# A change to a kernel

A Trainium2 kernel in raw Bass. Each change is traced through the code before it is run; then its result is given, and at the end why.

## The inputs

From the reference program:

~~~python
D_MODEL = 1024
BATCH = 1
SEQ = 512
DEPTH = 4
N_MIXERS = 3
N_FOX_LAYERS = (DEPTH + 2) // 3
N_GLA_LAYERS = (DEPTH + 1) // 3
N_GDN_LAYERS = DEPTH // 3
RMS_EPS = 1e-6
FOX_HEADS = 8
FOX_HEAD_DIM = D_MODEL // FOX_HEADS
FOX_WIDTH = FOX_HEADS * FOX_HEAD_DIM
FOX_BLOCK = 128
FOX_FGATE_BIAS = 3.0
FOX_IN_DIM = 4 * FOX_WIDTH + FOX_HEADS
GLA_HEADS = 4
GLA_KEY_DIM = D_MODEL // 2 // GLA_HEADS
GLA_VAL_DIM = D_MODEL // GLA_HEADS
GLA_WIDTH = GLA_HEADS * GLA_VAL_DIM
GLA_RANK = 16
GLA_TAU = 16.0
GLA_CHUNK = 64
GLA_IN_DIM = 2 * GLA_HEADS * GLA_KEY_DIM + 2 * GLA_WIDTH + GLA_RANK
GDN_QK_HEADS = 4
GDN_V_HEADS = 8
GDN_HEAD_DIM = D_MODEL // GDN_V_HEADS
GDN_WIDTH = GDN_V_HEADS * GDN_HEAD_DIM
GDN_CONV = 4
GDN_CHUNK = 64
GDN_CONV_DIM = 2 * GDN_QK_HEADS * GDN_HEAD_DIM + GDN_WIDTH
GDN_IN_DIM = GDN_CONV_DIM + GDN_WIDTH + 2 * GDN_V_HEADS
DEPTH_2 = 2
CHUNK = 64
Q_BLOCK = 128
N_MIXERS_2 = 2
ATTN_HEADS = 8
ATTN_HEAD_DIM = 64
ROPE_DIM = ATTN_HEAD_DIM // 4
def setup_inputs(seed=0):
    out = dict(first_inputs(seed))
    for name, value in second_inputs(seed + 1).items():
        if name != "x":
            out[name + "_2"] = value
    return out
def setup_inputs(seed=0):
    import zlib
    import numpy as np
    out = dict(_drawn_inputs(seed))
    spreads = {}
    factors = {'fox_q_gain': 8.0,
     'fox_k_gain': 8.0,
     'gla_o_gain': 3.705,
     'gdn_o_gain': 5.068,
     'attn_lambda_q1_2': 171.264,
     'attn_lambda_q2_2': 8.0,
     'attn_lambda_k2_2': 8.0,
     'attn_subln_g_2': 126.862,
     'attn_lambda_k1_2': 8.0}
    for name, (base, spread) in spreads.items():
        noise = np.random.default_rng([zlib.crc32(name.encode()), seed]).standard_normal(out[name].shape)
        drawn = base * np.exp(spread * noise) if base else spread * noise
        out[name] = jnp.asarray(drawn.astype(out[name].dtype))
    for name, factor in factors.items():
        out[name] = (out[name] * factor).astype(out[name].dtype)
    return out
~~~

## The kernel

This version passes the check below. Parts that the changes do not touch are left out, as marked.

~~~python
from contextlib import ExitStack
import concourse.bass as bass
import numpy as np
from concourse import mybir
F32 = mybir.dt.float32
F32R = mybir.dt.float32r
BF16 = mybir.dt.bfloat16
ALU = mybir.AluOpType
ACT = mybir.ActivationFunctionType
AX = mybir.AxisListType.X
P = 128
SEQ = 512
D = 1024
TT = SEQ // P
# ... lines 15 to 22 left out
GDN_QK = 4
GDN_V = 8
ATTN_HEADS = 8
CHUNK = 64
RMS_EPS = 1e-6
LN_EPS = 1e-5
ALPHA = 4 ** 0.25
NEG = -1e30
LAM_INIT = 0.8 - 0.6
# ... lines 32 to 44 stand in the diff
def head_piece(n):
    if n < 24:
        return 3 + n // 8, n // 2 % 4, n % 2
    return None
# ... lines 49 to 52 left out
SCORE_BANKS = ((0, 1), (2, 3), (4, 7))
OUT_BATCHES = (slice(24), slice(24, 28), slice(28, 32))
OTHER = (slice(CHUNK, P), slice(CHUNK))
# ... lines 56 to 68 left out
        for tt in range(TT):
# ... lines 70 to 75 left out
def lane(tt, g):
    return 2 * (tt % 2) + g
def rotary_tables():
# ... lines 79 to 81 left out
    table = np.zeros((2, P, SEQ), np.float32)
    table[0] = 1.0
    for c in range(0, P, P // 2):
        for m, sign in enumerate((-1.0, 1.0)):
            table[0, c + half * m:c + half * m + half] = np.cos(angle)
            table[1, c + half * m:c + half * m + half] = sign * np.sin(angle)
    return table
def block_masks():
    row, col = np.arange(P)[:, None], np.arange(P)[None, :]
# ... lines 91 to 97 stand in the diff
    at = dict(pair=0, full=0, filled=0, act=0, dve=0, gated=0, small=0, loads=0, rms=0, roots=0,
              squares=0, norms=0, added=0, ln=0, mixer={})
    def stage(kind, pairs=0, panels=0, full=0, filled=0, act=0, dve=0, gated=0,
              small=0, loads=0, rms=0, roots=0, squares=0, norms=0, added=0, ln=0, **more):
# ... lines 102 to 105 left out
        before = stages[-1] if stages else None
# ... lines 107 to 112 left out
        earlier = [s["norm"] for s in stages if "norm" in s]
# ... lines 114 to 136 left out
    def project(weights, layer, col, panels, rows, by, to, gated=0, sides=()):
# ... lines 138 to 180 left out
def six_mixer_stack(nc, t, out):
# ... lines 182 to 184 left out
    with ctx:
# ... lines 186 to 195 left out
        buf_a = sb("A", 96, [P, 8, SEQ])
# ... lines 197 to 257 left out
        wq = [sb(f"w_and_queries_{m}", (112, 80)[m], [P, GDN_V, 4, CHUNK]) for m in range(2)]
        k_dec = [heads(f"keys_decayed_{m}", (124, 92)[m]) for m in range(2)]
        qk_dec = [narrow(f"scores_decayed_{m}", 120 + 2 * m) for m in range(2)]
        solve_tiles = [[(heads if n == "solve_3" else narrow)(f"{n}_{parity}", at + offset) for n, offset in (
            ("cross_blocks", 0), ("inverse_transposed", 2), ("solve_1", 4), ("solve_2", 6), ("solve_3", 8), ("solve_4", 12))]
            for parity, at in enumerate((160, 64))]
        delta_state = heads("delta_state", 184)
        v_new = heads("values_new", 188)
# ... lines 266 to 272 stand in the diff
        out_norms = sb("gdn_out_norms", 198.75, [P, 4, 32])
        out_squares = sb("gdn_out_squares", 199.25, [P, P])
        selector = sb("row_selector", 192, [P, 16, P])
# ... lines 276 to 294 left out
        bank = [ctx.enter_context(nc.psum_tensor(f"bank{n}", [P, SEQ], F32)) for n in range(8)]
        def sem(name):
            return ctx.enter_context(nc.semaphore(name))
# ... lines 298 to 314 left out
        dve_step = sem("dve_own_step")
# ... lines 316 to 344 left out
        gdn = {n: sem("gdn_" + n) for n in (
            "silu", "rows", "turned", "logits", "logs", "g", "sums", "columns", "exps", "factors", "spread", "qk_ready", "keys_full",
            "keys_rows", "z_taken", "values_full", "values_rows", "selector", "out_squares", "out_means", "out_roots", "out_normed", "out_turned")}
        solve = {n: [sem(f"gdn_{n}_{q}") for q in range(4)] for n in (
# ... lines 349 to 352 left out
        def four_own(q):
            return bank[q][:, 0:4 * CHUNK].rearrange("p (a n) -> p a n", n=CHUNK)
        recur = {n: [sem(f"gdn_{n}_{g}") for g in range(2)] for n in (
            "ws", "v_new", "update", "state", "out_full", "out_free")}
        def solved(eng, g, tt, n, also=("act", "dve")):
            for name, steps in (("act", ACT_STEPS), ("dve", DVE_STEPS)):
                if n in steps and name in also:
                    eng.wait_ge(solve[name][lane(tt, g)], len(steps) * (tt // 2) + steps.index(n) + 1)
# ... lines 361 to 411 left out
        block = ctx.enter_context(nc.Block())
        @block.sync
        def _(sp):
            for tt in range(TT):
                sp.dma_start(x[:, tt], t["x"][0, tt * P:tt * P + P]).then_inc(x_loaded[tt], 16)
            def load_slot(pair, odd, parts):
                if not (isinstance(pair, int) and pair == 0):
                    sp.wait_ge(w_split, 8 * pair - 4 + 4 * odd)
                for dst, src in parts:
                    sp.dma_start(raw[:, odd][dst], src).then_inc(w_loaded[odd], 16)
            for st in stages:
# ... lines 423 to 457 left out
                if st["kind"] == "ffn_up":
                    half = COLS // 2
                    ws = [t[n][st["layer"]].rearrange("(kt p) n -> p kt n", p=P) for n in ("ffn_w_gate_2", "ffn_w_up_2")]
# ... lines 461 to 522 left out
        def _(pe):
# ... lines 524 to 563 left out
            def panel(pair, four, hi, lo, rows, wait_set, begin=dict, between=None, after_ln=False, turned=0):
                halves = 2 if between else 1
# ... lines 566 to 733 left out
            for st in stages:
# ... lines 735 to 742 left out
                if kind == "join":
# ... lines 744 to 835 left out
                    by_pair = st["norm"] in ("ln1", "ln2") and not st["last"]
# ... lines 837 to 1019 left out
                if kind == "gla":
# ... lines 1021 to 1046 left out
                    for tt in range(TT):
# ... lines 1048 to 1058 left out
                        for half in range(2):
# ... lines 1060 to 1063 left out
                            for h in range(GLA_HEADS if c else 0):
                                for m in range(2):
                                    at = (h % 2) * 256 + m * P + CHUNK * half
                                    ins = pe.matmul(bank[4 + h // 2][:, at:at + CHUNK],
# ... lines 1068 to 1070 left out
                                                    skip_group_check=True)
# ... lines 1072 to 1093 left out
                if kind == "gdn":
# ... lines 1095 to 1134 left out
                    def build(tt, g):
# ... lines 1136 to 1141 left out
                        ins.then_inc(solve["full"][lane(tt, g)], 1)
                    def products(tt, g):
                        pe.wait_ge(solve["decays"][lane(tt, g)], 3 * (tt // 2) + 2)
                        for m in range(2):
                            for i in range(2):
                                for c in range(2):
                                    at = slice(tt * P + CHUNK * c, tt * P + CHUNK * c + CHUNK)
                                    right = buf_a[:, (0 if m else GDN_QK) + 2 * g + i, at]
                                    ins = pe.matmul(bank[lane(tt, g)][halves[c], (2 * m + i) * CHUNK:(2 * m + i + 1) * CHUNK],
                                                    buf_a[:, GDN_QK + 2 * g + i, at], right, start=True, stop=True)
                        ins.then_inc(solve["full"][lane(tt, g)], 1)
                    def step(tt, g, n, left, right, flip=False):
                        if n > 1:
# ... lines 1155 to 1165 stand in the diff
                        for crossed in range(2):
                            if crossed:
                                crossings[0] += 1
                                ins.then_inc(first_quadrants, 1)
                                pe.wait_ge(first_quadrants, crossings[0])
                            for i in range(4):
                                for c, rows in enumerate(halves):
                                    d = halves[1 - c if crossed else c]
                                    at = i * P + CHUNK * c
                                    ins = pe.matmul(bank[lane(tt, g)][d, at:at + CHUNK], keys[rows, 4 * g + i, d],
                                                    solved_by[rows, 4 * g + i], start=True, stop=True)
                        ins.then_inc(solve["full"][lane(tt, g)], 1)
                    def solve_step(tt, g, n):
                        cross, inverse, x1, x2, x3, x4 = own_chunk(tt % 2)
# ... lines 1180 to 1182 left out
                        if n == 1:
                            pe.wait_ge(solve["prepared"][lane(tt, g)], 5 * (tt // 2) + 3)
# ... lines 1185 to 1216 left out
                        if n == 13:
                            step(tt, g, n, inverse, None, True)
                        if n == 14:
                            after(12)
                            step(tt, g, n, x3, x2)
                        if n == 15:
                            after(13, 14)
                            step(tt, g, n, x4, x2)
                        if n == 16:
# ... lines 1226 to 1233 stand in the diff
                        if c == 0:
                            pe.wait_ge(gdn["selector"], 1)
# ... lines 1236 to 1247 stand in the diff
                        pe.wait_ge(recur["v_new"][g], c + 1)
                        if c < 2 * TT - 1:
                            for i in range(4):
                                ins = pe.matmul(bank[6 + g][:, i * P:i * P + P], k_dec[tt % 2][rows, 4 * g + i],
                                                v_new[rows, 4 * g + i], start=True, stop=True)
                            ins.then_inc(recur["update"][g], 1)
                        for i in range(4):
                            ins = pe.matmul(bank[4 + g][OTHER[c % 2], i * P:i * P + P],
                                            qk_dec[tt % 2][rows, 4 * g + i, 0:CHUNK], v_new[rows, 4 * g + i], start=False,
                                            stop=i == 3, skip_group_check=True)
                        ins.then_inc(recur["out_full"][g], 1)
                    parts = list(GATE_PARTS)
                    for tt, g, turn in staggered():
                        if (tt, turn) == (1, 0):
                            pe.wait_ge(gdn["z_taken"], KT)
                        if turn == 0:
                            build(tt, g)
                        if turn == 1:
# ... lines 1266 to 1271 stand in the diff
                        for c, odd, k in parts[:PARTS_A_TIME]:
                            if odd == k == 0:
                                pe.wait_ge(gdn["z_taken"], c - 1)
                            piece(st["pair"] + c // 4, c % 4, odd, bank[2 + c % 2], False, k)
# ... lines 1276 to 1278 left out
        @block.scalar
        def _(act):
            steps = [0]
            def link(ins):
                steps[0] += 1
                ins.then_inc(act_step, 1)
                act.wait_ge(act_step, steps[0])
# ... lines 1286 to 1294 left out
            def load_vectors(st):
                if st["gated"]:
                    act.wait_ge(gated_low, st["gated"])
                for dst, src in prep_loads(st):
                    with nc.allow_non_contiguous_dma(reason="a few kilobytes of small vectors"):
                        act.dma_start(dst, src).then_inc(mixer_loaded, 16)
            def weights_high(pair, odd):
# ... lines 1302 to 1305 left out
                act.activation(w_hi[:, odd], raw[:, odd], ACT.Copy).then_inc(w_high, 1)
            def high(st, h):
# ... lines 1308 to 1311 left out
                act.activation(g_hi[:, h], gated_tile(st, h)[:], ACT.Copy).then_inc(gated_high, 1)
# ... lines 1313 to 1315 left out
            def inverse_root(st, norm, n_rows):
# ... lines 1317 to 1319 left out
                act.activation(y, y, ACT.Exp, scale=-0.5).then_inc(root_out, 1)
            def square_tiles(st, tiles, base=0, norm=0):
                squares = scratch(st, norm)["squares"]
                for k, src in enumerate(tiles):
# ... lines 1324 to 1328 left out
                    act.activation(o, src, ACT.Square).then_inc(squares_done, 1)
# ... lines 1330 to 1336 left out
            def side(st, name):
                for h in (int(name[-1]), int(name[-1]) + 1) if name.startswith("gla gates") else ():
                    act.wait_ge(gla["abs"], h + 1)
                    link(act.activation(gate_abs[:, h % 2], gate_abs[:, h % 2], ACT.Exp, scale=-1.0))
                    act.activation(gate_abs[:, h % 2], gate_abs[:, h % 2], ACT.Ln, bias=1.0).then_inc(gla["log"], 1)
                    act.wait_ge(gla["sums"], h + 1)
                    act.activation(decayed[:, h], gate_log[:, h % 2], ACT.Exp, scale=1 / 16.0)\
                        .then_inc(gla["decays"], 1)
                    act.activation(grown[:, h], gate_log[:, h % 2], ACT.Exp, scale=-1 / 16.0)\
# ... lines 1346 to 1353 stand in the diff
                    act.wait_ge(gdn["columns"], 1)
                    act.activation(small[:, 4], small[:, 2], ACT.Exp).then_inc(gdn["exps"], 1)
                    act.activation(small[:, 3], small[:, 3], ACT.Exp).then_inc(gdn["exps"], 1)
# ... lines 1357 to 1359 left out
            for st in stages:
                kind, nth = st["kind"], st["nth"]
                if kind in ("fill", "join"):
# ... lines 1363 to 1402 left out
                    def standardise(tt):
                        act.wait_ge(row_factors, st["ln"] + tt + 1)
                        act.activation(x[:, tt], x[:, tt], ACT.Identity, bias=soft[:, 8 + tt:9 + tt],
                                       scale=stat[:, 8 + tt:9 + tt]).then_inc(rows_ready, 1)
                    def scale_and_high(p, g):
# ... lines 1408 to 1414 left out
                        for k in range(4):
                            kt = 4 * g + k
                            ins = act.activation(work[:, kt], bank[4 * p + kt // 2][:, (kt % 2) * 2 * P:(kt % 2 + 1) * 2 * P],
                                                 ACT.Identity, bias=norm_cols[:, 1, kt:kt + 1],
                                                 scale=norm_cols[:, 0, kt:kt + 1])
# ... lines 1420 to 1485 left out
                if kind == "ffn_up":
                    def up(j, four, first=False):
# ... lines 1488 to 1493 left out
                        for m in range(2):
# ... lines 1495 to 1497 left out
                            act.activation(o, hidden[:, m], ACT.Copy).then_inc(h_high, 1)
# ... lines 1499 to 1502 left out
                if kind == "fox":
# ... lines 1504 to 1516 left out
                    def exponentials(n):
# ... lines 1518 to 1522 left out
                        act.activation(fox_probs[:, n % 2, 0:keys], bank[2 + n % 3][:, 0:keys], ACT.Exp,
                                       bias=soft[:, n % 4:n % 4 + 1], accum_out=soft[:, 4 + n % 4:5 + n % 4])\
# ... lines 1525 to 1586 left out
                if kind == "attn":
                    act.wait_ge(diff["lam_in"], 1)
                    act.activation(lam_work[:, 0:2], lam_work[:, 0:2], ACT.Exp).then_inc(diff["lam_out"], 1)
# ... lines 1590 to 1593 left out
                    def take_head(p, pos):
# ... lines 1595 to 1598 left out
                        src = bank[pos] if p == 2 else bank[(4, 7)[pos % 2]]
                        act.activation(rotary_in[:], src[:], ACT.Copy).then_inc(diff["copied"], 1)
                    def pair_exponentials(n):
                        i = n % TT
                        keys = (i + 1) * P
                        for c in range(2):
# ... lines 1605 to 1608 left out
                            src = bank[SCORE_BANKS[score_slot(n)][c]]
                            act.activation(pair_probs[:, n % 2, c, 0:keys], src[:, 0:keys], ACT.Exp,
                                           bias=soft[:, k:k + 1], accum_out=soft[:, 6 + k:7 + k])\
# ... lines 1612 to 1619 left out
                    def take_out(h):
                        act.wait_ge(diff["weighed"], TT * h + TT)
                        act.activation(buf_d[:, h], bank[5][:], ACT.Copy).then_inc(diff["out_taken"], 1)
# ... lines 1623 to 1666 left out
                if kind == "gla":
# ... lines 1668 to 1672 left out
                    for tt in range(TT):
# ... lines 1674 to 1676 left out
                        act.activation(k_rows[:, tt], bank[4 + tt % 2][:], ACT.Copy).then_inc(gla["keys_rows"], 1)
# ... lines 1678 to 1704 left out
                if kind == "gdn":
# ... lines 1706 to 1719 left out
                    for tt in range(TT):
                        act.wait_ge(gdn["keys_full"], tt + 1)
                        act.activation(key_rows[:, tt], bank[6 + tt % 2][:], ACT.Copy).then_inc(gdn["keys_rows"], 1)
                    def decays(tt, g):
                        s, four, u = solve["decays"][lane(tt, g)], slice(4 * g, 4 * g + 4), tt // 2
                        cross, inverse, x1, x2, _, x4 = own_chunk(tt % 2)
                        x3 = solve_tiles[tt % 2][4]
                        act.wait_ge(solve["prepared"][lane(tt, g)], 5 * u + 1)
                        act.activation(x2[:, four], x2[:, four], ACT.Exp, scale=-1.0).then_inc(s, 1)
                        act.activation(x3[:, four], bank[lane(tt, g)][:].rearrange("p (a n) -> p a n", n=P), ACT.Exp)\
                            .then_inc(s, 1)
                        act.wait_ge(solve["prepared"][lane(tt, g)], 5 * u + 2)
                        o = qk_dec[tt % 2][:, four, 0:CHUNK]
                        act.activation(o, o, ACT.Exp).then_inc(s, 1)
                    def take_step(tt, g, n):
                        four = slice(4 * g, 4 * g + 4)
                        act.wait_ge(solve["full"][lane(tt, g)], n_full * (tt // 2) + 2 + n)
                        if n == 2:
                            act.wait_ge(solve["prepared"][lane(tt, g)], 5 * (tt // 2) + 4)
                        cross, inverse, x1, x2, x3, x4 = own_chunk(tt % 2)
                        dst = {1: x2, 2: x3, 3: x4, 5: x1, 6: x2, 8: x3, 10: x4, 11: x1, 12: x3, 13: x4, 15: x1}
                        if n == 16:
                            act.activation(wq[tt % 2][:, four, 0::3],
                                           bank[lane(tt, g)][:].rearrange("p (a c n) -> p a c n", c=2, n=CHUNK), ACT.Copy)\
                                .then_inc(solve["act"][lane(tt, g)], 1)
# ... lines 1745 to 1750 stand in the diff
                        act.activation(u_rows[rows, tt, 4 * g:4 * g + 4],
                                       bank[4 + g][OTHER[c % 2]].rearrange("p (a n) -> p a n", n=P), ACT.Copy)\
                            .then_inc(recur["out_free"][g], 1)
                    def square_out(tt, g, i):
                        act.wait_ge(recur["out_free"][g], 2 * tt + 2)
# ... lines 1756 to 1758 left out
                        act.activation(out_squares[:], u_rows[:, tt, 4 * g + i], ACT.Square, accum_out=out_norms[:, 0, n:n + 1])\
                            .then_inc(gdn["out_squares"], 1)
                    def out_root(k):
                        u, y = [out_norms[:, m, OUT_BATCHES[k]] for m in (0, 1)]
                        act.wait_ge(gdn["out_means"], k + 1)
                        link(act.activation(y, u, ACT.Ln))
                        act.activation(y, y, ACT.Exp, scale=-0.5).then_inc(gdn["out_roots"], 1)
                    finished = [c for c, odd, k in GATE_PARTS for _ in range(odd == 1 and k == HALF - 1)]
                    at_entry = [-(-GATE_PARTS.index((c, 1, HALF - 1)) // PARTS_A_TIME) for c in finished]
                    for entry, (tt, g, turn) in enumerate(staggered()):
                        if turn == 0:
# ... lines 1770 to 1775 stand in the diff
                            square_out(tt, g, SQUARE_TURNS.index(turn))
                        if entry in at_entry:
                            c = finished[at_entry.index(entry)]
                            wait_bank(act, st, c // 4, c % 4)
                            act.activation(buf_d[:, c], bank[2 + c % 2][:], ACT.Copy).then_inc(gdn["z_taken"], 1)
                        if (tt, g, turn) == (TT - 1, 1, BUILD_TURNS):
# ... lines 1782 to 1796 left out
        def _(dve):
            steps = [0]
            def link(ins):
                steps[0] += 1
                ins.then_inc(dve_step, 1)
                dve.wait_ge(dve_step, steps[0])
            def low(st, h):
                dve.wait_ge(gated_high, st["gated"] + h + 1)
                dve.tensor_tensor(g_lo[:, h], gated_tile(st, h)[:], g_hi[:, h].bitcast(F32), ALU.subtract).then_inc(gated_low, 1)
# ... lines 1806 to 1814 left out
            def norm_rows(st, src, n_rows, count, eps, norm=0, base=0, n_squares=16):
                dve.wait_ge(squares_used, st["squares"] + base + n_squares)
                u, y, t = [scratch(st, norm)[n][0:n_rows] for n in ("mean_squares", "reciprocals", "newton")]
                dve.tensor_scalar(u, src[0:n_rows], 1.0 / count, eps, ALU.mult, ALU.add).then_inc(root_in, 1)
# ... lines 1819 to 1829 left out
            def prep(st):
                dve.wait_ge(mixer_loaded, 16 * st["loads"])
                n = {"fox": FOX_HEADS, "gla": GLA_RANK, "gdn": 2 * GDN_V}.get(st["layer_kind"])
                if n:
                    link(dve.memset(s_pair[:].bitcast(F32), 0.0))
                    link(dve.tensor_copy(s_pair[:, :, 0:n], s_raw[:, :, 0:n]))
                    dve.tensor_tensor(s_pair[:, :, 32:32 + n], s_raw[:, :, 0:n], s_pair[:, :, 0:n].bitcast(F32),
                                      ALU.subtract).then_inc(small_split, 1)
# ... lines 1838 to 1852 left out
            def side(st, name, four):
                last = bank[4 * four + 3]
                if name.endswith("logits"):
                    n = {"gla": GLA_RANK, "gdn": 2 * GDN_V}[name.split()[0]]
                    dve.wait_ge(small_full, st["small"])
# ... lines 1858 to 1866 left out
                for h in (int(name[-1]), int(name[-1]) + 1) if name.startswith("gla gates") else ():
                    x_, a_ = gate_log[:, h % 2], gate_abs[:, h % 2]
                    dve.wait_ge(gla["gates"], h + 1)
                    if h >= 2:
                        dve.wait_ge(gla["decays"], 2 * h - 2)
# ... lines 1872 to 1876 left out
                    link(dve.tensor_tensor(a_, x_, a_, ALU.subtract))
                    dve.tensor_tensor_scan(x_, resets[:], a_, 0.0, ALU.mult, ALU.add).then_inc(gla["sums"], 1)
                if name == "gdn turned":
                    a, b = [last[:, 0:64].rearrange("p (t m n) -> p m t n", t=TT, m=2)[:, m] for m in range(2)]
# ... lines 1881 to 1893 stand in the diff
                    link(dve.tensor_copy(small[:, 2], columns[:, 0:32]))
                    link(dve.tensor_copy(cum_rows[0:GDN_V], last[0:GDN_V]))
# ... lines 1896 to 1902 stand in the diff
                kind, nth = st["kind"], st["nth"]
                if kind in ("fill", "join"):
                    norm, nth_fill = st["norm"], st["filled"] // 8
# ... lines 1906 to 1945 left out
                    def transposed_low(tt):
                        if st["last"]:
                            return
                        for n in (2 * tt, 2 * tt + 1):
# ... lines 1950 to 1952 left out
                            dve.tensor_tensor(xt_lo[at], bank[n][:].rearrange("p (k n) -> p k n", k=4),
                                              xt_hi[at].bitcast(F32), ALU.subtract).then_inc(dve_freed, 1)
# ... lines 1955 to 2041 left out
                if kind == "project":
# ... lines 2043 to 2047 left out
                    for j in range(st["panels"]):
                        if j < len(st.get("sides", ())) and st["sides"][j]:
                            side(st, st["sides"][j], j % 2)
                        for b in range(4 if st.get("by", "dve") == "dve" else 0):
                            wait_bank(dve, st, j, b)
                            src = bank[4 * (j % 2) + b]
                            n = 4 * j + b
                            if to in ("A", "B", "C"):
                                dst = {"A": buf_a, "B": buf_b, "C": buf_c}[to]
                                o = c_rows[:, b, COLS * j:COLS * j + COLS] if st["rows"] else dst[:, n]
                                dve.tensor_copy(o, src[:]).then_inc(dve_freed, 1)
# ... lines 2059 to 2069 left out
                            if to == "gated conv":
# ... lines 2071 to 2073 left out
                                dve.tensor_tensor(buf_a[:, n], buf_a[:, n], src[:], ALU.mult).then_inc(dve_freed, 1)
                                dve.wait_ge(dve_freed, st["dve"] + n + 1)
                                taps(buf_b[:, n], buf_a[:, n], [cols[:, 8 * k + n:8 * k + n + 1] for k in range(3)])
                            if to == "gate G":
# ... lines 2078 to 2080 left out
                                dve.tensor_tensor(gated_conv[:], buf_b[:, n], src[:], ALU.mult).then_inc(dve_freed, 1)
# ... lines 2082 to 2206 left out
                if kind == "attn":
# ... lines 2208 to 2212 left out
                    def pair_max(n):
                        for c in range(2):
# ... lines 2215 to 2220 left out
                            src = bank[SCORE_BANKS[score_slot(n)][c]]
# ... lines 2222 to 2232 left out
                    def rotate(p, pos):
                        c, h = 4 * (p - 2) + pos, 2 * (p - 2) + pos // 2
                        dst, scale = (buf_b[:, h], 1.0) if pos % 2 else (buf_a[:, h], 64 ** -.5)
# ... lines 2236 to 2281 left out
                    for h in range(ATTN_HEADS):
# ... lines 2283 to 2290 left out
                        dve.scalar_tensor_tensor(g_lo[:, h], bank[ROW_BANKS[h % len(ROW_BANKS)]][:], cols[:, 1:2], g_hi[:, h].bitcast(F32),
                                                 ALU.mult, ALU.subtract).then_inc(gated_low, 1)
                if kind == "gla":
                    dve.wait_ge(w_used[1], st["pair"])
                    for h in range(GLA_HEADS):
                        dve.wait_ge(gla["decays"], 2 * h + 2)
# ... lines 2297 to 2309 left out
                    for c in range(7):
# ... lines 2311 to 2315 left out
                        for g in range(2):
                            dve.wait_ge(gla["update"], 2 * c + g + 1)
                            for h in (2 * g, 2 * g + 1):
                                o = slice(h * 256, h * 256 + 256)
                                src = bank[6 + g][:, (h % 2) * 256:(h % 2) * 256 + 256]
# ... lines 2321 to 2345 left out
                if kind == "gdn":
                    def wide(ap, n=P):
                        return ap.unsqueeze(2).to_broadcast([P, ap.shape[1], n])
                    def four_of(b):
                        return bank[b][:].rearrange("p (a n) -> p a n", n=P)
# ... lines 2351 to 2365 left out
                    dve.tensor_copy(small[:, 7], small[:, 4]).then_inc(gdn["factors"], 1)
                    dve.wait_ge(gdn["values_rows"], 2 * TT)
                    def paired(ap):
                        return ap.unsqueeze(2).to_broadcast([P, 2, 2, ap.shape[2]])
                    def by_pair(ap):
                        return ap.rearrange("p (a b) n -> p a b n", b=2)
                    def masked(mask):
                        return mask.unsqueeze(1).to_broadcast([P, 4, CHUNK])
                    def build(tt, g, turn):
                        four, at = slice(4 * g, 4 * g + 4), slice(tt * GDN_V + 4 * g, tt * GDN_V + 4 * g + 4)
                        kq, m = bank[lane(tt, g)][:, 0:4 * CHUNK].rearrange("p (c a n) -> p c a n", c=2, n=CHUNK), tt % 2
                        cross, inverse, x1, x2, _, x4 = own_chunk(m)
                        x3, decayed_qk = solve_tiles[m][4], qk_dec[m][:, four, 0:CHUNK]
                        u = tt // 2
                        if turn == 0:
                            dve.wait_ge(solve["full"][lane(tt, g)], n_full * (tt // 2) + 1)
                            if tt >= 2:
                                dve.wait_ge(recur["out_full"][g], 2 * (tt - 1))
                            for c, rows in enumerate(halves):
# ... lines 2385 to 2420 stand in the diff
                        if n in ACT_STEPS:
                            solved(dve, g, tt, n, ("act",))
                        if n in (1, 11):
                            o, other = (inverse if n == 1 else x2)[:, four], masked(own_identity)
                        elif n == 14:
# ... lines 2426 to 2448 stand in the diff
                            h = 4 * g + i
                            ins = dve.scalar_tensor_tensor(
                                delta_state[:, h], delta_state[:, h], chunk_decay[:, c // 2, h, c % 2:c % 2 + 1],
# ... lines 2452 to 2454 left out
                        ins.then_inc(recur["state"][g], 1)
# ... lines 2456 to 2462 left out
                    def out_normalise(tt, h0, n):
                        o, at = u_rows[:, tt, h0:h0 + n], tt * GDN_V + h0
                        dve.tensor_tensor(o, o, wide(out_norms[:, 1, at:at + n]), ALU.mult).then_inc(gdn["out_normed"], 1)
# ... lines 2466 to 2471 left out
                    for tt, g, turn in staggered():
                        if turn < BUILD_TURNS:
                            build(tt, g, turn)
                        if turn - BUILD_TURNS + 1 in DVE_STEPS:
                            take_step(tt, g, turn - BUILD_TURNS + 1)
# ... lines 2477 to 2485 stand in the diff
                                out_mean(0)
                            if turn == BUILD_TURNS + 14:
                                out_factors(0)
                                out_normalise(0, 0, 8)
                            if turn == RECURRENCE_TURNS[1]:
                                out_normalise(1, 0, 8)
                            if turn == RECURRENCE_TURNS[2]:
# ... lines 2493 to 2533 left out
~~~

## The check

Each version is built for the chip and then run in the instruction-level simulator with its race detector on. The run must end, and the outputs must be finite and agree with the reference within bounds. A version can fail by a data race, a semaphore race, a deadlock, NaN or inf, wrong values, a read of memory that it has not written, or a refusal by the build. The simulator fills memory that was never written with NaN and refuses most reads of bytes that still belong to an earlier tile.

## Change 1, to the kernel above

~~~diff
--- before.py
+++ after.py
@@ -32,13 +32,13 @@
 LAYERS = ("fox", "gla", "gdn", "fox", "attn", "ffn", "conv", "ffn")
 SWAP = [*range(8, 16), *range(8), *range(16, 32)]
 ACT_STEPS = (1, 2, 3, 5, 6, 8, 10, 11, 12, 13, 15, 16)
-DVE_STEPS = (1, 4, 7, 9, 11, 14, 17)
-LAST_STEP = 17
-BUILD_TURNS = 5
+DVE_STEPS = (1, 4, 7, 9, 11, 14)
+LAST_STEP = 16
+BUILD_TURNS = 4
 TURNS = BUILD_TURNS + LAST_STEP
 RECURRENCE_TURNS = (TURNS, TURNS + 1, TURNS + 2, TURNS + 3)
 SQUARE_TURNS = (TURNS + 4, TURNS + 5, TURNS + 6, TURNS + 7)
-TILE_TURNS = 13
+TILE_TURNS = 12
 GLA_FILLERS = {0: (2, 0), 1: (2, 1), 2: (3, 0), 3: (3, 1), 5: (4, 0), 6: (4, 1)}
 HEAD_ORDER = (0, 2, 1, 3)
 PAIRED = ((0, 0), (1, 0), (0, 1), (1, 1), (2, 0), (3, 0), (2, 1), (3, 1))
@@ -91,7 +91,8 @@
     same = row // CHUNK == col // CHUNK
     r, c = row % CHUNK, np.arange(CHUNK)[None, :]
     block = r // 16 == c // 16
-    return np.stack([np.hstack([block & (c < r), r <= c]), np.hstack([~block & (c < r), r == c]), same]).astype(np.float32)
+    return np.stack([np.hstack([-1.0 * (block & (c < r)), np.where(r <= c, 0.0, NEG)]),
+                     np.hstack([-1.0 * (~block & (c < r)), r == c]), same]).astype(np.float32)
 PREP_LOADS = {"fox": 4, "gla": 4, "gdn": 9, "attn": 7, "conv": 3}
 def plan(layers):
     stages = []
@@ -266,7 +267,7 @@
         u_rows = buf_c[:].rearrange("p (t c) (a n) -> p t (c a) n", t=TT, n=P)
         masks = sb("block_masks", 196, [P, 3, P])
         in_block, across_blocks, same_chunk = masks[:, 0, 0:CHUNK], masks[:, 1, 0:CHUNK], masks[:, 2]
-        own_tri, own_identity = masks[:, 0, CHUNK:], masks[:, 1, CHUNK:]
+        own_limit, own_identity = masks[:, 0, CHUNK:], masks[:, 1, CHUNK:]
         halves = [slice(CHUNK * c, CHUNK * c + CHUNK) for c in range(2)]
         small = sb("gate_columns", 197.5, [P, 8, 32])
         chunk_decay = sb("chunk_decay", 198.5, [P, TT, GDN_V, 2])
@@ -1155,11 +1156,9 @@
                             solved(pe, g, tt, n - 1)
                         for i in range(4):
                             for c, rows in enumerate(halves):
-                                h, o = 4 * g + i, four_own(lane(tt, g))[rows, i]
-                                if n == 17:
-                                    o = bank[lane(tt, g)][rows, i * P:i * P + P]
-                                ins = pe.matmul(o, left[rows, h], own_identity[rows] if flip else right[rows, h],
-                                                start=True, stop=True)
+                                h = 4 * g + i
+                                ins = pe.matmul(four_own(lane(tt, g))[rows, i], left[rows, h],
+                                                own_identity[rows] if flip else right[rows, h], start=True, stop=True)
                         ins.then_inc(solve["full"][lane(tt, g)], 1)
                     def keys_step(tt, g, keys, solved_by):
                         solved(pe, g, tt, 15)
@@ -1226,8 +1225,15 @@
                             after(15)
                             pe.wait_ge(solve["prepared"][lane(tt, g)], 5 * (tt // 2) + 5)
                             keys_step(tt, g, solve_tiles[tt % 2][4], x1)
-                        if n == 17:
-                            step(tt, g, n, x1, u_rows[:, tt])
+                    def solved_values(c, g):
+                        tt, rows = c // 2, halves[c % 2]
+                        if c:
+                            pe.wait_ge(recur["out_free"][g], c)
+                        pe.matmul(bank[4 + g][OTHER[c % 2], 0:CHUNK], same_chunk[0:CHUNK, CHUNK:], same_chunk[0:CHUNK, CHUNK:],
+                                  start=True, stop=False, skip_group_check=True)
+                        for i in range(4):
+                            pe.matmul(bank[4 + g][rows, i * P:i * P + P], solve_tiles[tt % 2][2][rows, 4 * g + i],
+                                      u_rows[rows, tt, 4 * g + i], start=i == 0, stop=False, skip_group_check=True)
                     def read_state(c, g):
                         tt, half = c // 2, c % 2
                         solved(pe, g, tt, 16)
@@ -1236,12 +1242,10 @@
                         else:
                             pe.wait_ge(recur["state"][g], c)
                         pe.wait_ge(solve["prepared"][lane(tt, g)], 5 * (tt // 2) + 4)
-                        if c:
-                            pe.wait_ge(recur["out_free"][g], c)
                         for i in range(4):
                             both = wq[tt % 2][:, 4 * g + i, 2 * half:2 * half + 2].rearrange("p a n -> p (a n)")
                             ins = pe.matmul(bank[4 + g][:, i * P:i * P + P], both, delta_state[:, 4 * g + i],
-                                            start=i == 0, stop=False, skip_group_check=True)
+                                            start=False, stop=False, skip_group_check=True)
                         ins.then_inc(recur["ws"][g], 1)
                     def write_state(c, g):
                         tt, rows = c // 2, slice(CHUNK * (c % 2), CHUNK * (c % 2) + CHUNK)
@@ -1266,6 +1270,8 @@
                             products(tt, g)
                         if BUILD_TURNS <= turn < TURNS:
                             solve_step(tt, g, turn - BUILD_TURNS + 1)
+                        if turn in (RECURRENCE_TURNS[0] - 1, RECURRENCE_TURNS[2]):
+                            solved_values(2 * tt + (turn == RECURRENCE_TURNS[2]), g)
                         if turn in RECURRENCE_TURNS:
                             part = RECURRENCE_TURNS.index(turn)
                             (write_state if part % 2 else read_state)(2 * tt + part // 2, g)
@@ -1346,8 +1352,8 @@
                         .then_inc(gla["decays"], 1)
                 if name == "gdn turned":
                     act.wait_ge(gdn["logits"], 1)
-                    link(act.activation(small[:, 1], small[:, 1], ACT.Exp, scale=-1.0))
-                    act.activation(small[:, 1], small[:, 1], ACT.Ln, bias=1.0).then_inc(gdn["logs"], 1)
+                    link(act.activation(small[:, 1:3], small[:, 1:3], ACT.Exp, scale=-1.0))
+                    act.activation(small[:, 1:3], small[:, 1:3], ACT.Ln, bias=1.0).then_inc(gdn["logs"], 1)
                     act.activation(vec[:, 0:32], vec[:, 0:32], ACT.Exp).then_inc(gdn["logs"], 1)
                     act.activation(small[:, 5], small[:, 5], ACT.Sigmoid).then_inc(gdn["logs"], 1)
                 if name == "gdn sums":
@@ -1745,6 +1751,11 @@
                         else:
                             act.activation(dst[n][:, four], four_own(lane(tt, g)), ACT.Copy)\
                                 .then_inc(solve["act"][lane(tt, g)], 1)
+                    def new_values(c, g):
+                        rows = halves[c % 2]
+                        act.wait_ge(recur["ws"][g], c + 1)
+                        act.activation(v_new[rows, 4 * g:4 * g + 4], bank[4 + g][rows].rearrange("p (a n) -> p a n", n=P),
+                                       ACT.Copy).then_inc(recur["v_new"][g], 1)
                     def take_out(c, g):
                         tt, rows = c // 2, slice(CHUNK * (c % 2), CHUNK * (c % 2) + CHUNK)
                         act.wait_ge(recur["out_full"][g], c + 1)
@@ -1770,6 +1781,8 @@
                             decays(tt, g)
                         if turn - BUILD_TURNS + 1 in ACT_STEPS:
                             take_step(tt, g, turn - BUILD_TURNS + 1)
+                        if turn in RECURRENCE_TURNS[0::2]:
+                            new_values(2 * tt + RECURRENCE_TURNS.index(turn) // 2, g)
                         if turn in RECURRENCE_TURNS[1::2]:
                             take_out(2 * tt + RECURRENCE_TURNS.index(turn) // 2, g)
                         if turn in SQUARE_TURNS:
@@ -1881,13 +1894,15 @@
                     dve.wait_ge(gdn["turned"], 1)
                     link(dve.tensor_tensor(by_tile(small[:, 0]), a, by_tile(vec[:, 32:64]), ALU.add))
                     link(dve.tensor_copy(by_tile(small[:, 5]), b))
+                    link(dve.scalar_tensor_tensor(small[:, 2], small[:, 5], -1.0, small[:, 5], ALU.mult, ALU.max))
+                    link(dve.tensor_scalar(small[:, 6], small[:, 5], 0.0, None, ALU.min))
                     dve.scalar_tensor_tensor(small[:, 1], small[:, 0], -1.0, small[:, 0], ALU.mult, ALU.max)\
                         .then_inc(gdn["logits"], 1)
                     dve.wait_ge(gdn["logs"], 3)
                     link(dve.scalar_tensor_tensor(small[:, 0], small[:, 0], 0.0, small[:, 1], ALU.max, ALU.add))
                     dve.scalar_tensor_tensor(small[:, 0], small[:, 0], -1.0, vec[:, 0:32], ALU.mult, ALU.mult)\
                         .then_inc(gdn["g"], 1)
-                    link(dve.tensor_scalar(small[:, 6], small[:, 5], -1.0, None, ALU.mult))
+                    link(dve.tensor_tensor(small[:, 6], small[:, 6], small[:, 2], ALU.subtract))
                 if name == "gdn sums":
                     columns = bank[4 * four + 2]
                     dve.wait_ge(gdn["sums"], 1)
@@ -1896,7 +1911,7 @@
                     dve.tensor_tensor(small[:, 3], columns[:, 32:64], small[:, 2], ALU.subtract)\
                         .then_inc(gdn["columns"], 1)
                     dve.wait_ge(gdn["exps"], 2)
-                    link(dve.tensor_tensor(small[:, 4], small[:, 4], small[:, 5], ALU.mult))
+                    link(dve.scalar_tensor_tensor(small[:, 4], small[:, 4], -1.0, small[:, 5], ALU.mult, ALU.mult))
             norm_loads = 0
             dve.wait_ge(consts, N_CONSTS)
             for st in stages:
@@ -2385,36 +2400,33 @@
                                 ins = dve.tensor_tensor(x1[rows, four], four_of(lane(tt, g))[rows, :, halves[c]],
                                                         wide(small[:, 2, at], CHUNK)[rows], ALU.subtract)
                             link(ins)
-                            dve.tensor_scalar(x2[:, four], x1[:, four], 0.0, None, ALU.max)\
-                                .then_inc(solve["prepared"][lane(tt, g)], 1)
-                            dve.tensor_scalar(decayed_qk, x1[:, four], 0.0, None, ALU.min)\
+                            dve.scalar_tensor_tensor(x2[:, four], x1[:, four], 0.0, wide(small[:, 6, at], CHUNK),
+                                                     ALU.max, ALU.subtract).then_inc(solve["prepared"][lane(tt, g)], 1)
+                            dve.scalar_tensor_tensor(decayed_qk, x1[:, four], 0.0, masked(own_limit), ALU.min, ALU.min)\
                                 .then_inc(solve["prepared"][lane(tt, g)], 1)
                         if turn == 2:
                             dve.wait_ge(solve["full"][lane(tt, g)], n_full * u + 2)
                             dve.wait_ge(solve["decays"][lane(tt, g)], 3 * u + 1)
                             link(dve.tensor_tensor(by_pair(x2[:, four]), by_pair(x2[:, four]), paired(kq[:, 0]), ALU.mult))
-                            link(dve.tensor_tensor(x2[:, four], x2[:, four], wide(small[:, 6, at], CHUNK), ALU.mult))
-                        if turn == 3:
                             dve.wait_ge(solve["decays"][lane(tt, g)], 3 * u + 3)
                             link(dve.tensor_tensor(by_pair(decayed_qk), by_pair(decayed_qk), paired(kq[:, 1]), ALU.mult))
                             link(dve.tensor_tensor(cross[:, four], x2[:, four], masked(across_blocks), ALU.mult))
                             dve.wait_ge(solve["prepared"][lane(tt, g)], 5 * u + 2)
                             dve.tensor_tensor(x1[:, four], x2[:, four], masked(in_block), ALU.mult)\
                                 .then_inc(solve["prepared"][lane(tt, g)], 1)
-                        if turn == 4:
+                        if turn == 3:
                             keys = key_rows[:, tt, 2 * g * P:(2 * g + 2) * P].rearrange("p (a n) -> p a n", n=P)
                             link(dve.tensor_tensor(by_pair(k_dec[m][:, four]), paired(keys),
                                                    by_pair(wide(small[:, 3, at])), ALU.mult))
                             dve.wait_ge(solve["decays"][lane(tt, g)], 3 * u + 2)
                             link(dve.tensor_copy(chunk_decay[:, tt, four], x3[:, four, CHUNK - 1::CHUNK]))
-                            link(dve.tensor_tensor(by_pair(wq[m][:, four, 1:3].rearrange("p a c n -> p a (c n)")),
-                                                   paired(buf_a[:, 2 * g:2 * g + 2, tt * P:tt * P + P]),
-                                                   by_pair(x3[:, four]), ALU.mult))
-                            dve.tensor_tensor(decayed_qk, decayed_qk, masked(own_tri), ALU.mult)\
+                            dve.tensor_tensor(by_pair(wq[m][:, four, 1:3].rearrange("p a c n -> p a (c n)")),
+                                              paired(buf_a[:, 2 * g:2 * g + 2, tt * P:tt * P + P]),
+                                              by_pair(x3[:, four]), ALU.mult)\
                                 .then_inc(solve["prepared"][lane(tt, g)], 1)
                     def take_step(tt, g, n):
                         four = slice(4 * g, 4 * g + 4)
-                        src = four_of(lane(tt, g)) if n == 17 else four_own(lane(tt, g))
+                        src = four_own(lane(tt, g))
                         cross, inverse, x1, x2, _, x4 = own_chunk(tt % 2)
                         x3 = solve_tiles[tt % 2][4]
                         dve.wait_ge(solve["full"][lane(tt, g)], n_full * (tt // 2) + 2 + n)
@@ -2426,23 +2438,12 @@
                             o = other = x2[:, four]
                         else:
                             o = other = inverse[:, four]
-                        if n == 17:
-                            ins = dve.tensor_copy(u_rows[:, tt, four], src)
-                        else:
-                            ins = dve.tensor_tensor(o, other, src, ALU.add)
-                        ins.then_inc(solve["dve"][lane(tt, g)], 1)
+                        dve.tensor_tensor(o, other, src, ALU.add).then_inc(solve["dve"][lane(tt, g)], 1)
                         if n == 14:
                             at = slice(tt * GDN_V + 4 * g, tt * GDN_V + 4 * g + 4)
                             keys = key_rows[:, tt, 2 * g * P:(2 * g + 2) * P].rearrange("p (a n) -> p a n", n=P)
                             dve.tensor_tensor(by_pair(x3[:, four]), paired(keys), by_pair(wide(small[:, 4, at])), ALU.mult)\
                                 .then_inc(solve["prepared"][lane(tt, g)], 1)
-                    def new_values(c, g):
-                        tt, rows = c // 2, slice(CHUNK * (c % 2), CHUNK * (c % 2) + CHUNK)
-                        four = slice(4 * g, 4 * g + 4)
-                        solved(dve, g, tt, LAST_STEP)
-                        dve.wait_ge(recur["ws"][g], c + 1)
-                        dve.tensor_tensor(v_new[rows, four], u_rows[rows, tt, four], four_of(4 + g)[rows], ALU.subtract)\
-                            .then_inc(recur["v_new"][g], 1)
                     def update(c, g):
                         dve.wait_ge(recur["update"][g], c + 1)
                         for i in range(4):
@@ -2477,9 +2478,7 @@
                         if turn in RECURRENCE_TURNS:
                             part = RECURRENCE_TURNS.index(turn)
                             c = 2 * tt + part // 2
-                            if part % 2 == 0:
-                                new_values(c, g)
-                            elif c < 2 * TT - 1:
+                            if part % 2 and c < 2 * TT - 1:
                                 update(c, g)
                         if (tt, g) == (TT - 1, 1):
                             if turn == BUILD_TURNS + 12:
~~~

### Trace

1. The hunks, in diff order.
- Constants: step 17 goes, so `DVE_STEPS` has 6 entries, `LAST_STEP` is 16, `BUILD_TURNS` 4, `TURNS` 20 and `TILE_TURNS` 12.
- `block_masks`: the strict masks become -1, and the `r <= c` mask becomes 0 or `NEG`.
- `own_tri` becomes `own_limit`.
- PE `step` loses its n == 17 branch.
- PE gains `solved_values`, which writes bank 4+g from `solve_1` and `u_rows`.
- `read_state` loses its `out_free` wait and uses `start=False`.
- PE loop: `solved_values` runs at turns 19 and 22.
- ACT: Exp and Ln cover `small[:, 1:3]`. `new_values` moves here from DVE.
- DVE gate math: `small` columns 2, 6 and 4 change.
- DVE build turns are merged, the tri multiply is gone, and `take_step` and the loop are trimmed.

2. Signs and algebra. Before, x2 = exp(-max(x1,0)) · kq · (-beta), with +1 masks. Now `small[:, 6]` = min(b,0) - log(1+exp(-|b|)), which is log beta. Then x2 = max(x1,0) - log beta, and ACT `scale=-1.0` gives beta · exp(-max(x1,0)). The -1 masks restore the sign in `cross` and in x1. `small[:, 4]` is now -exp·beta, so step 16 delivers -W. The bank then holds U + (-W)S, which equals the old `u_rows` minus the bank. For qk, min(x1, 0, limit) leaves -1e30 where r > c, and Exp gives 0 there. The values agree. No printed line reads `small[:, 7]`, a copy of column 4.

3. Is `small` ordered? DVE writes columns 5, 2 and 6 under `link`, each waiting on `dve_step`, then column 1 with `gdn["logits"]`. ACT waits `logits` 1, and its Exp is linked before Ln. `logs` still gets 3 increments, and DVE waits 3 before reading columns 1 and 2. The Sigmoid on column 5 comes after both DVE readers. The later `tensor_copy(small[:, 2], ...)` follows the linked subtract. Ordered throughout.

4. Counts. `prepared` per tile: turn 0 gives 2, turn 2 gives 3, turn 3 gives 4, and step 14 gives 5. The waits 5u+1 to 5u+5 keep their meanings. Number 4 now rides on the `wq` write, with `k_dec`, `chunk_decay` and `qk_dec` linked before it. That covers `read_state` and ACT's overwrite of x3 at n == 2. `decays` still gives 3. `full` now gives 1+1+16 = 18 per tile. `n_full` is defined in lines left out, so whether it follows `LAST_STEP` is not shown.

5. Do the written bits come out right in bank 4+g? Take c = 0. The first matmul uses `same_chunk[0:CHUNK, CHUNK:]`, a 64x64 block of zeros, and writes partitions 64:128, columns 0:64, with `start=True`. As the Trainium skill describes the PSUM bits, that clears the bank in quadrants 2 and 3, then sets columns 0:64 there over data 0. The i = 0 matmul with `start=True` clears only quadrants 0 and 1; i = 1..3 find clear bits and overwrite. `read_state` with `start=False` covers all 128 partitions. Rows 0:64 add -WS onto U. In rows 64:128, columns 0:64 add onto 0 and the rest overwrite, giving qS. `both` is slots 0,1 (W, q) for half 0 and slots 2,3 (q, W) for half 1, matching `halves[c % 2]` and `OTHER[c % 2]`. At c = 1 and c = 7 the halves swap and the argument is the same.

6. Could two row tiles collide in that bank? For odd c, the zero matmul uses rows 0:64 into partitions 0:64, and the value matmuls use rows 64:128 into partitions 64:128. The quadrants are disjoint. For even c, both use row tile 0. `keys_step` needs `first_quadrants` because there different row tiles hit one quadrant. The next matmul here contracts over all 128 rows and so shares array rows with the 64-row ones. The skill reports the collision for different row tiles of one tiling mode; it gives no case of a 64-row tile followed by a full one. MATMULs start and complete in program order. No fault is established, and a small doubt stays.

7. Who wrote what `solved_values` reads? `solve_tiles[tt % 2][2]` is `solve_1`, a [P, 8, 64] tile that ACT step 15 writes as x1. At turn 19, PE has just run `keys_step`, which waits `solved(pe, g, tt, 15)`. `u_rows` holds the values; DVE waits `values_rows` 2·TT before any build, and PE reaches here through `prepared`. `take_out(c)` writes only `u_rows[halves[c % 2], tt]`, after `out_full` c+1, so after the read. `take_out(c-1)` touches the other half of that tile or another tile.

8. Is bank 4+g free? For c ≥ 1, `out_free` ≥ c means `take_out(c-1)` is done, and PE already waited for `v_new` c, so the ACT read of `new_values(c-1)` is over. For c = 0 there is no direct wait, and earlier users of banks 4 and 5 stand in omitted lines. The chain through the DVE `values_rows` wait covers the value transposes.

9. Reuse of x1 by tile tt+2: DVE turn 0 waits `out_full` ≥ 2(tt-1), counting the later tile. For tile 2 that is 2, raised by `write_state(1)` after `solved_values(1)`. For tile 3 it is 4. `k_dec`, `wq` and `qk_dec` fall under the same wait. Lane banks: step 16's reader is ACT, and PE itself waits `solved(pe, g, tt, 16)` in `read_state` before tile tt+2 begins. That closes it even without the step 17 wait.

10. `new_values` on ACT removes `solved(dve, ..., LAST_STEP)`, which guarded `u_rows` from step 17 and is no longer needed. It waits `ws` c+1. `v_new[rows]` was last read by `write_state(c-2)`, earlier on PE than that `ws`. The ACT PSUM read runs while PE waits for `v_new` before touching that bank. No conflict.

11. Deadlock? Tile tt's recurrence ends at turn 23, and tile tt+2 starts at 24 (formerly 25 and 26), the same margin. In turn 20: PE `read_state`, ACT `new_values`. In turn 21: PE `write_state`, DVE `update`, ACT `take_out`. In turn 22: `solved_values` waits `out_free` 2tt+1, raised in turn 21. No cycle. Tile 2's squares fall at tile 3's turns 12 to 15, ahead of `out_mean(0)` at 16.

12. Gate pieces: `(tt, turn) == (1, 0)` waits `z_taken` KT, and tile 0 now has 12 lead turns instead of 13. Should some parts still be unissued there, PE would hang. `PARTS_A_TIME`, `GATE_PARTS` and `staggered` are left out, so this cannot be counted.

13. Build rules: the new DVE operands are SBUF tiles or broadcasts with one scalar each, ACT reads PSUM legally, and matmul outputs are at most 128 columns.

14. Weighing: no printed line shows a fault. The riskiest access is the `start=False` state read over a half-cleared bank; the zero matmul on `OTHER[c % 2]` closes it, with `out_free` guarding the reuse. The remaining doubts are the gate-piece schedule and the change from 64-row to 128-row tiles. The forecast is a pass.

Verdict before the run: it passes the check (chance of passing: 82 in 100).

### Result

The version passed the check. It also gave the right result on a Trainium2 chip.

## Why change 1 passed

A near version failed with a data race:

~~~text
PsumBankConflict: PSUM bank conflict (core 0): PE WRITE(bank0) and the earlier DVE READ(bank0) both use PSUM bank 0, partitions 0-31, and nothing orders them: the earlier instruction is DVE instruction #575 and engine PE is only synchronized with DVE instructions through #574.
Prior Instruction I-16906 : DVE TensorTensor wait:S[gdn_decays_0]>=3 out=[dt.float32@scores_decayed_0_115_set:[[512, 128], [1, 256]]] in=[dt.float32@scores_decayed_0_115_set:[[512, 128], [1, 256]], dt.float32@bank0_set+128:[[512, 128], [64, 2], [0, 2], [1, 64]]] op=AluOpType.mult  update:S[dve_own_step]++1
[cut]
~~~

From that version to this one:

~~~diff
--- before.py
+++ after.py
@@ -2409,4 +2409,6 @@
                             dve.wait_ge(solve["decays"][lane(tt, g)], 3 * u + 1)
                             link(dve.tensor_tensor(by_pair(x2[:, four]), by_pair(x2[:, four]), paired(kq[:, 0]), ALU.mult))
+                            dve.wait_ge(solve["decays"][lane(tt, g)], 3 * u + 3)
+                            link(dve.tensor_tensor(by_pair(decayed_qk), by_pair(decayed_qk), paired(kq[:, 1]), ALU.mult))
                             link(dve.tensor_tensor(cross[:, four], x2[:, four], masked(across_blocks), ALU.mult))
                             dve.wait_ge(solve["prepared"][lane(tt, g)], 5 * u + 2)
@@ -2414,6 +2416,4 @@
                                 .then_inc(solve["prepared"][lane(tt, g)], 1)
                         if turn == 3:
-                            dve.wait_ge(solve["decays"][lane(tt, g)], 3 * u + 3)
-                            link(dve.tensor_tensor(by_pair(decayed_qk), by_pair(decayed_qk), paired(kq[:, 1]), ALU.mult))
                             keys = key_rows[:, tt, 2 * g * P:(2 * g + 2) * P].rearrange("p (a n) -> p a n", n=P)
                             link(dve.tensor_tensor(by_pair(k_dec[m][:, four]), paired(keys),
~~~

The weak place is the DVE read of `kq[:, 1]`. `kq` lies in `bank[lane(tt, g)]`, columns 0 to 255, and PE's solve step 1 writes the same columns through `four_own`. That step's printed gate is `pe.wait_ge(solve["prepared"][lane(tt, g)], 5 * (tt // 2) + 3)`. The third `prepared` increment must therefore follow every DVE read of `kq`.

In this version turn 2 reads `kq[:, 0]`, waits `decays` 3u+3 and reads `kq[:, 1]` under `link`. Only then does it write `x1` with the third increment.

The near version left the second read in turn 3, after that increment. Its message shows that read: a multiply on `scores_decayed_0`, input `bank0_set+128` (128 = 2 × 64, the start of `kq[:, 1]`), waiting `gdn_decays_0` ≥ 3. PE was synchronized only through DVE #574, and the read is #575. #574 is likely the `x1` multiply that signals. The PE write is not identified and is likely step 1's matmul.

The kernel before the change had the read in turn 3 too, but ahead of the same signal, which stood in turn 3 as well.

The order comes from the code. The Trainium skill's PSUM rule, no two engines on one bank and quadrant at once, makes it necessary, and the message reports that conflict.

The trace in hindsight. No step reached the deciding point either. Step 4 recounted `prepared` ("turn 2 gives 3") and what number 4 covers, but never asked which bank reads number 3 releases. Step 9 treated lane-bank reuse only at step 16. The other real risks, the `start=False` read over seeded bits and the reuse of bank 4+g, were closed in steps 5, 8 and 10.

Step 4 on `n_full`, step 8 on c = 0 and step 12 rested on left-out lines. The pass settles `n_full` and the gate-piece schedule. The chip's right result speaks for step 6's tile change in the runs made.

To carry over. When build turns are merged or a read is moved across a semaphore increment, list every PSUM read that the increment releases to the next TensorE write, and check that each stands before it. Correct counts alone do not show this.
